# A change to a kernel

A Trainium2 kernel in raw Bass. Each change is traced through the code before it is run; then its result is given, and at the end why.

## The inputs

From the reference program:

~~~python
D_MODEL = 1024
BATCH = 1
SEQ = 512
DEPTH = 2
N_A_LAYERS = DEPTH // 2
N_B_LAYERS = DEPTH - N_A_LAYERS
RET_HEADS = 4
RET_QK_DIM = D_MODEL // RET_HEADS
RET_V_DIM = 2 * RET_QK_DIM
RET_CHUNK = 128
DIFF_HEAD_DIM = 64
DIFF_HEADS = D_MODEL // (2 * DIFF_HEAD_DIM)
Q_BLOCK = 128
D_FF = ((8 * D_MODEL // 3 + 127) // 128) * 128
CONV_WIDTH = 3
ROPE_BASE = 10000.0
EPS = 1e-6
N_MIXERS = 2
N_CONV_LAYERS = (DEPTH + N_MIXERS - 1) // N_MIXERS
N_NSA_LAYERS = DEPTH // N_MIXERS
CONV_WIDTH_2 = 31
N_HEADS = 16
HEAD_DIM = 64
N_KV = 4
GROUP = N_HEADS // N_KV
ROT_DIM = HEAD_DIM // 4
ROPE_THETA = 500000.0
CMP_LEN = 32
CMP_STRIDE = 16
CMP_HIDDEN = 256
SEL_LEN = 64
SEL_TOPK = 16
WINDOW = 512
D_FF_2 = 2816
FFN_CONV_WIDTH = 3
PROJ_SIZES = (N_HEADS * HEAD_DIM,) + (N_KV * HEAD_DIM,) * 6 + (3 * N_HEADS,)
PROJ_COLS = sum(PROJ_SIZES)
_drawn_inputs = setup_inputs
def setup_inputs(seed=0):
    out = dict(first_inputs(seed))
    for name, value in second_inputs(seed + 1).items():
        if name != "x":
            out[name + "_2"] = value
    return out
def setup_inputs(seed=0):
    import zlib
    import numpy as np
    out = dict(_drawn_inputs(seed))
    spreads = {}
    factors = {'kv_norm': 2.99,
     'b_norm_pre': 4.516,
     'b_norm_post': 5.005,
     'b_subln': 4.434,
     'ffn_norm_post': 2.83,
     'mix_norm_g_2': 3.315,
     'conv_b_pw1_2': 8.0,
     'conv_b_dw_2': 4.732,
     'conv_ln_g_2': 3.366,
     'conv_ln_b_2': 8.0,
     'conv_b_pw2_2': 5.994,
     'nsa_q_norm_2': 8.0,
     'nsa_kc_norm_2': 8.0,
     'nsa_ks_norm_2': 8.0,
     'nsa_kw_norm_2': 8.0,
     'nsa_pe_k_2': 8.0,
     'nsa_pe_v_2': 4.439,
     'ffn_b_dw_2': 7.938}
    for name, (base, spread) in spreads.items():
        noise = np.random.default_rng([zlib.crc32(name.encode()), seed]).standard_normal(out[name].shape)
        drawn = base * np.exp(spread * noise) if base else spread * noise
        out[name] = __import__('jax').numpy.asarray(drawn.astype(out[name].dtype))
    for name, factor in factors.items():
        out[name] = (out[name] * factor).astype(out[name].dtype)
    return out
~~~

## The kernel

This version passes the check below. Parts that the changes do not touch are left out, as marked.

~~~python
import math
from contextlib import ExitStack, contextmanager
import numpy as np
import concourse.bass as bass
from concourse import mybir
F32 = mybir.dt.float32
F32R = mybir.dt.float32r
ALU = mybir.AluOpType
ACT = mybir.ActivationFunctionType
AX_X = mybir.AxisListType.X
P = 128
T = 512
TB = T // P
D = 1024
DC = D // P
F = 2816
FC = F // P
EPS = 1e-6
BIG = -1e30
LN, SILU, SIGMOID = "natural_log_exp_and_others", "silu_and_others", "sigmoid_and_others"
UC = 8
RH, RDK, RDV = 4, 256, 512
# ... lines 23 to 27 left out
NH, NG, HD = 16, 4, 64
# ... lines 29 to 31 left out
HID = 256
# ... lines 33 to 35 left out
        self.n, self.base, self.was = 0, 0, None
    def take(self):
        n, self.n = self.n, self.n + 1
        return n % 2, self.base + n // 2
# ... lines 40 to 42 left out
        self.base = self.base + i * (per // 2)
    def leave(self, rounds, per):
        n, self.base = self.was
# ... lines 46 to 48 left out
    def __init__(self, sem=None):
        self.sem, self.n, self.base, self.was = sem, 0, 0, None
    def next(self):
        self.n += 1
        return self.base + self.n
    def last(self):
        return self.base + self.n
    def enter(self, i, per):
        self.was = (self.n, self.base)
        self.base = self.base + i * per
    def leave(self, rounds, per):
        n, self.base = self.was
# ... lines 61 to 63 left out
def rounds(eng, count, *counted):
    with eng.Fori(0, count) as i:
        for counter, per in counted:
            counter.enter(i, per)
        yield i
    for counter, per in counted:
        counter.leave(count, per)
PARAM_ROWS = (
# ... lines 72 to 80 left out
PARAM_AT = {}
# ... lines 82 to 85 left out
NPARAM = _at
PARAM_TILES = (NPARAM + P - 1) // P
# ... lines 88 to 93 left out
RET_TABLE = 2 * T + RH * T
# ... lines 95 to 101 left out
    half = HD // 8
# ... lines 103 to 141 left out
        done = 0
# ... lines 143 to 148 left out
ROW_DMAS = 8 + sum((PARAM_AT[n] % P + r - 1) // P + 1 for n, r in PARAM_ROWS[:-4])
def program(nc, a, out, first=0, last=len(PHASES) - 1):
    run = [first <= n <= last for n in range(len(PHASES))]
    with ExitStack() as ctx:
        def sb(name, shape, dt=F32):
            return ctx.enter_context(nc.sbuf_tensor(name, shape, dt))
        def sem(name):
            return ctx.enter_context(nc.semaphore(name))
        x = sb("x", [P, DC, T])
        raw = [sb(f"raw{s}", [P, UC, P]) for s in range(2)]
        w_hi = [sb(f"w_hi{s}", [P, UC, P], F32R) for s in range(2)]
        w_lo = [sb(f"w_lo{s}", [P, UC, P], F32R) for s in range(2)]
        const = sb("const", [P, NCONST])
        params = sb("params", [P, PARAM_TILES * P])
        eps = sb("eps", [P, 1])
        sq = [sb(f"sq{s}", [P, T]) for s in range(2)]
        acc = sb("acc", [P, T])
        log_ms = sb("log_ms", [P, T])
        rs = sb("rs", [P, T])
        y = [sb(f"y{s}", [P, T]) for s in range(2)]
        xh = sb("xh", [P, DC, T], F32R)
        xl = sb("xl", [P, DC, T], F32R)
        dif_sm = sb("dif_sm", [P, 32])
        def c_(name):
            return const[:, CONST_AT[name]:CONST_AT[name] + P]
# ... lines 174 to 176 left out
        base = -(-nc.sbuf_base // 32) * 32
# ... lines 178 to 183 left out
            def place(self, name, shape, dt=F32):
                t = nc.alloc_sbuf_tensor_at(name, shape, dt, offset=base + self.at)
                self.at += -(-4 * int(np.prod(shape[1:])) // 32) * 32
                assert self.at <= room - 64, (name, self.at, room)
                return t
        KB = 1024
        m = Map()
# ... lines 191 to 196 stand in the diff
        ffn_hT = Map(m.at).place("ffn_hT", [P, DC, T])
        ffn_g = m.place("ffn_g", [P, T])
        ffn_u = m.place("ffn_u", [P, T])
# ... lines 200 to 205 left out
        ret_hi = m.place("ret_hi", [P, RH * RDV // P, T], F32R)
        ret_lo = m.place("ret_lo", [P, RH * RDV // P, T], F32R)
        ret_hT = Map(m.at).place("ret_hT", [P, DC, T])
        ret_tab = m.place("ret_tab", [P, RET_TABLE])
        ret_raw = m.place("ret_raw", [P, 2, T])
        ret_q = m.place("ret_q", [P, 2, T])
# ... lines 212 to 220 stand in the diff
        att_hi = m.place("att_hi", [P, AH, T], F32R)
        att_lo = m.place("att_lo", [P, AH, T], F32R)
        dif_hT = Map(m.at).place("dif_hT", [P, DC, T])
# ... lines 224 to 233 left out
        dif_lp, dif_lq = acc[:, 0:4 * 64], acc[:, 4 * 64:6 * 64].rearrange("p (o c) -> p o c", o=2)
        lam_sum, lam_exp, neg_lam, sub_g = dif_sm[:, 0:2], dif_sm[:, 2:4], dif_sm[:, 4:5], dif_sm[:, 5:6]
# ... lines 236 to 283 left out
        lin = [ctx.enter_context(nc.psum_tensor(f"lin{s}", [P, T], F32)) for s in range(2)]
        stat = ctx.enter_context(nc.psum_tensor("stat", [P, T], F32))
        trp = ctx.enter_context(nc.psum_tensor("trp", [P, TB, P], F32))
        att = ctx.enter_context(nc.psum_tensor("att", [P, 4, T], F32))
        raw_full = [sem(f"raw_full{s}") for s in range(2)]
        slot_taken = sem("slot_taken")
        hi_done = [sem(f"hi_done{s}") for s in range(2)]
        lo_done = [sem(f"lo_done{s}") for s in range(2)]
        unit_done = [sem(f"unit_done{s}") for s in range(2)]
        bank_free = [sem(f"bank_free{s}") for s in range(2)]
        x_ready = sem("x_ready")
        x_seen = sem("x_seen")
        sq_ready = sem("sq_ready")
        sq_used = sem("sq_used")
# ... lines 298 to 300 left out
        rs_ready = sem("rs_ready")
        y_ready = sem("y_ready")
        xh_ready = sem("xh_ready")
        xl_ready = sem("xl_ready")
        t_ready = sem("t_ready")
        h_ready = sem("h_ready")
        const_in = sem("const_in")
        x_landed = sem("x_landed")
        rows_in = sem("rows_in")
        tr_done = sem("tr_done")
        par_done = sem("par_done")
        xo_done = sem("xo_done")
        out_done = sem("out_done")
        eps_set = sem("eps_set")
# ... lines 315 to 330 stand in the diff
        d_lp = sem("d_lp")
        d_lam = sem("d_lam")
# ... lines 333 to 423 left out
        def broad(tile):
            return tile[:, :, :].rearrange("p (c h) n -> p c (h n)", h=4)
        def w_cols(w, k0, kc, n):
            rows_ = w[k0 * P:(k0 + kc) * P, n:n + P] if isinstance(n, int) else w[k0 * P:(k0 + kc) * P, bass.ds(n, P)]
            return rows_.rearrange("(c p) n -> p c n", p=P)
        block = ctx.enter_context(nc.Block())
        @block.sync
        def _(sp):
            units = Turns()
            def load(src, kc=UC):
                s, t = units.take()
                sp.wait_ge(lo_done[s], t + 1)
                sp.sem_inc(slot_taken, 1)
                sp.dma_start(raw[s][:, 0:kc, :], src).then_inc(raw_full[s], 16)
            def project(w, kcs, outputs, column=0):
                with rounds(sp, outputs // 2, (units, 2 * len(kcs))) as i:
                    for o in range(2):
                        for n, kc in enumerate(kcs):
# ... lines 442 to 451 stand in the diff
                    load(w_cols(w_up, 0, UC, i * P))
                    load(w_cols(w_up, 0, UC, i * P + F))
                project(w_down, (8, 8, 6), DC)
# ... lines 455 to 523 left out
        def _(pool):
            pre, upd = Tally(), Tally()
            pool.memset(eps[:, :], EPS).then_inc(eps_set, 1)
            def low_parts(hi=xh, lo=xl):
                for c in range(DC):
                    n = pre.next()
                    pool.wait_ge(xh_ready, n)
                    pool.tensor_tensor(lo[:, c, :], y[c % 2][:, :], hi[:, c, :].bitcast(F32), ALU.subtract).then_inc(xl_ready, 1)
            def add_update():
                for c in range(DC):
                    pool.wait_ge(t_ready, upd.next())
                    pool.tensor_tensor(x[:, c, :], x[:, c, :], y[c % 2][:, :], ALU.add).then_inc(x_ready, 1)
            def elsewhere(counter):
# ... lines 537 to 543 stand in the diff
                elsewhere(upd)
            if run[2]:
                elsewhere(pre)
                elsewhere(pre)
# ... lines 548 to 551 left out
            if run[4]:
                low_parts()
                for c in range(DC):
                    for k in range(1, POOL_TAPS):
                        pool.wait_ge(c_scaled, c * POOL_TAPS + k + 1)
                        first_ = con_x[:, 0, :] if k == 1 else con_p[:, c % 2, :]
# ... lines 558 to 576 left out
        def _(pe):
# ... lines 578 to 594 left out
            def output(hi, lo, kcs, fresh=None, cols=T, sums=False):
                b, t = banks.take()
                pe.wait_ge(bank_free[b], t + 1)
                for n, kc in enumerate(kcs):
                    unit(lin[b][:, 0:cols], hi, lo, UC * n, kc, n == 0, n == len(kcs) - 1,
                         None if fresh is None else lambda k, n=n: fresh(UC * n + k), sums)
                return b
            def sum_square(start, stop):
                v = squares.next()
                pe.wait_ge(sq_ready, v)
                pe.matmul(stat[:, :], c_("ones"), sq[(squares.n - 1) % 2][:, :], start=start, stop=stop).then_inc(sq_used, 1)
            def norm_x(copies=1):
                for c in range(DC):
                    sum_square(c == 0, c == DC - 1)
                first_ = pre.n
                for c in range(DC * copies):
                    pre.next()
                return lambda k: (xl_ready, first_ + k + 1)
            def project(hi, lo, kcs, outputs, fresh=None):
                with rounds(pe, outputs // 2, (units, 2 * len(kcs)), (banks, 2)):
                    for o in range(2):
                        output(hi, lo, kcs, fresh if o == 0 else None)
            def sum_acc():
                for c in range(DC):
# ... lines 619 to 666 stand in the diff
                pe.wait_ge(sq_ready, v)
                pe.matmul(dst[:, 0:cols], c_("halves"), sq[(squares.n - 1) % 2][:, 0:cols], start=True, stop=True).then_inc(sq_used, 1)
            def partners(dst, src, count):
                pe.wait_ge(n_yn, count)
                pe.matmul(dst, c_("swap"), src, start=True, stop=True).then_inc(n_sw, 1)
            def nsa():
                NC = NG * NCMP
                first_ = pre.n
# ... lines 675 to 996 left out
            def ffn(post, summed):
                first_ = pre.n
# ... lines 999 to 1004 left out
                with rounds(pe, FC - 1, (units, 2), (banks, 2)):
                    output(xh, xl, (UC,))
                    output(xh, xl, (UC,))
                n_ffn[0] += 1
                done_ = n_ffn[0] * FC
                project(ffn_hi, ffn_lo, (8, 8, 6), DC, lambda k: (f_lo, done_ - FC + k + 1))
# ... lines 1011 to 1032 stand in the diff
                ffn(True, False)
            if run[2]:
                diff()
# ... lines 1036 to 1055 left out
        def _(act):
            units, banks, squares, rss, accs = Turns(), Turns(), Tally(), Tally(), Tally()
            pre, upd, ys = Tally(), Tally(), Tally()
            def split_next(last_ones=False, twice=False):
                split(*multiplied(), last_ones, twice)
            def multiplied():
                s, t = units.take()
                act.wait_ge(unit_done[s], t + 1)
                return s, t
# ... lines 1065 to 1072 left out
            def square(src, scale=1.0, cols=T, apart=False):
                v = squares.next()
                if squares.n > 2 or not isinstance(v, int):
                    act.wait_ge(sq_used, v - 2)
                if apart:
                    act.sem_inc(x_seen, 1)
                act.activation(sq[(squares.n - 1) % 2][:, 0:cols], src, ACT.Square, scale=scale).then_inc(sq_ready, 1)
            def inverse_rms(n, src=None, cols=T, dst=rs):
                v = rss.next()
                src = stat if src is None else src
                act.activation(log_ms[:, 0:cols], src[:, 0:cols], ACT.Ln, scale=1.0 / n, bias=eps[:, :]).then_inc(ln_done, 1)
                act.wait_ge(ln_done, v)
                act.activation(dst[:, 0:cols], log_ms[:, 0:cols], ACT.Exp, scale=-0.5).then_inc(rs_ready, 1)
            def gained_x(c, value, gain, g0):
                act.wait_ge(x_ready, value)
                act.sem_inc(x_seen, 1)
                act.activation(xh[:, at(c), :], x[:, at(c), :], ACT.Copy, scale=col(gain, c + g0)).then_inc(xh_ready, 1)
                pre.next()
                square(x[:, at(c), :], apart=not isinstance(c, int))
            def norm_x(his=(xh,)):
                act.preload_act_table_set(LN)
                for c in range(DC):
                    act.wait_ge(x_ready, upd.n * DC + c + 1)
                    square(x[:, c, :])
                act.wait_ge(sq_used, squares.last())
                inverse_rms(D)
                for hi in his:
                    for c in range(DC):
# ... lines 1101 to 1108 stand in the diff
                        split_next(no_more and o * nu + n >= 2 * nu - 2)
                    b, t = banks.take()
                    square(lin[b][:, :])
                    act.activation(hT[:, k, :] if isinstance(k, int) else hT[:, bass.ds(k, 1), :], lin[b][:, :], ACT.Copy).then_inc(bank_free[b], 1)
# ... lines 1113 to 1128 left out
            def residual_out(nu, final=False, then=None):
# ... lines 1130 to 1142 left out
                if final:
                    for o in range(2 * nu):
                        split_next(o >= 2 * nu - 2)
                for o in range(DC):
# ... lines 1147 to 1195 stand in the diff
                act.preload_act_table_set(LN)
                def x_rms():
                    act.wait_ge(sum_done, accs.next())
# ... lines 1199 to 1202 left out
                def k_rms(i):
                    act.wait_ge(sq_used, squares.last() if i == 3 else squares.last() - 1)
# ... lines 1205 to 1216 left out
                def place_v(i):
                    act.wait_ge(n_vr, i + 1)
                    src = (trp[:, :, :], stat[:, :].rearrange("p (k q) -> p k q", q=P))[i % 2]
                    act.activation(v_all[:, :, i // 2, (i % 2) * P:(i % 2 + 1) * P], src, ACT.Copy).then_inc(n_v, 1)
# ... lines 1221 to 1406 left out
            def diff(final):
# ... lines 1408 to 1445 left out
                def place(n):
                    b = n % TB
                    if b == 0 and n:
                        act.wait_ge(d_pv, n // TB)
                    act.wait_ge(d_tr, n + 1)
                    act.activation(dif_pt[:, 0:b + 1, b * P:(b + 1) * P], trp[:, 0:b + 1, :], ACT.Copy).then_inc(d_pt, 1)
# ... lines 1452 to 1483 left out
                        banks.take()
                    place(n)
# ... lines 1486 to 1492 stand in the diff
                    act.wait_ge(sq_used, squares.last())
                else:
# ... lines 1495 to 1499 left out
                width = 2 * FC if kind == 1 else FC
                with rounds(act, FC, (units, 2), (banks, 2), (f_n, 1)) as i:
                    n = f_n.next()
                    for u in range(2):
                        split_next()
                        banks.take()
                        if u == 0 or kind == 1:
                            act.wait_ge(f_h[u], n)
                            act.activation((ffn_g, ffn_u)[u][:, :], ffn_h[u][:, :], ACT.Identity,
                                           scale=col(cw, i + ((layer * 3 + 2) * width + u * FC)),
                                           bias=col(cb, i + (layer * width + u * FC))).then_inc(f_cu[u], 1)
                        if u == 0:
                            act.wait_ge(f_cv[0], n)
                            act.activation(ffn_s[:, :], ffn_g[:, :], ACT.Silu).then_inc(f_silu, 1)
                    act.wait_ge(f_prod, n)
                    act.activation(ffn_hi[:, bass.ds(i, 1), :], ffn_p[:, :], ACT.Copy).then_inc(f_hi, 1)
                if kind == 1:
                    project_out(ffn_hT, 3, final, ("kv_norm", 0) if layer == 0 else None, between=(3, 5))
                    upd.next()
                else:
# ... lines 1520 to 1541 stand in the diff
            if run[2]:
                diff(last == 2)
# ... lines 1544 to 1549 left out
            if run[6]:
                act.wait_ge(x_ready, (upd.n + 1) * DC)
# ... lines 1552 to 1556 left out
        def _(dve):
# ... lines 1558 to 1570 left out
            def norm_x(gain, g0):
                for c in range(DC):
                    squares.next()
                dve.wait_ge(rs_ready, rss.next())
                scaled(gain, g0)
# ... lines 1576 to 1585 left out
            def add_square():
                v = squares.next()
                dve.wait_ge(sq_ready, v)
                dve.wait_ge(sq_used, v - 1)
                dve.tensor_tensor(acc[:, :], acc[:, :], sq[(squares.n - 1) % 2][:, :], ALU.add).then_inc(sq_used, 1)
# ... lines 1591 to 1636 left out
            def residual_out(nu, bias=None, final=False, then=None):
# ... lines 1638 to 1653 left out
                if then is not None:
                    dve.memset(acc[:, :], 0.0).then_inc(acc_zero, 1)
# ... lines 1656 to 1661 left out
                    for o in range(2):
                        one(o, i * 2 + o, False)
                if final:
# ... lines 1665 to 1724 stand in the diff
                def scaled_out(dst, ready, value):
                    b, _t = banks.take()
                    s, t = units.n % 2, units.base + units.n // 2
                    dve.wait_ge(unit_done[s], t + 1)
                    dve.tensor_tensor(dst, lin[b][:, :], n_rs[:, :], ALU.mult).then_inc(ready, 1)
                    dve.wait_ge(ready, value)
                    dve.sem_inc(bank_free[b], 1)
# ... lines 1732 to 2072 left out
            def ffn(kind, layer, final):
# ... lines 2074 to 2116 left out
                else:
                    residual_out(3, None, final, ("mix_norm_g_2", DC) if layer == 0 else None)
            n_u = [0]
            upd_t = Tally()
# ... lines 2121 to 2135 stand in the diff
                ffn(1, 0, last == 1)
            if run[2]:
                diff(last == 2)
# ... lines 2139 to 2172 left out
~~~

## The check

Each version is built for the chip and then run in the instruction-level simulator with its race detector on. The run must end, and the outputs must be finite and agree with the reference within bounds. A version can fail by a data race, a semaphore race, a deadlock, NaN or inf, wrong values, a read of memory that it has not written, or a refusal by the build. The simulator fills memory that was never written with NaN and refuses most reads of bytes that still belong to an earlier tile.

## Change 1, to the kernel above

~~~diff
--- before.py
+++ after.py
@@ -191,6 +191,8 @@
         x_in = m.place("x_in", [P, TB, D])
         rows = m.place("rows", [P, PARAM_TILES, P])
         x_out = m.place("x_out", [P, TB, D])
+        gain_rows = m.place("gain_rows", [DC, P])
+        gain_cols = m.place("gain_cols", [P, DC])
         m = Map()
         ffn_hi = m.place("ffn_hi", [P, FC, T], F32R)
         ffn_lo = m.place("ffn_lo", [P, FC, T], F32R)
@@ -212,9 +214,10 @@
         ret_k = m.place("ret_k", [P, 2, T])
         ret_v = m.place("ret_v", [P, TB, RDV])
         ret_g = m.place("ret_g", [P, RDV // P, T])
-        ret_o = m.place("ret_o", [P, RDV // P, T])
+        ret_m = m.place("ret_m", [P, 2, T])
         ret_s23 = [m.place(f"ret_s{j}", [P, T - j * P]) for j in (2, 3)]
-        ret_m = ret_o
+        ret_rs = m.place("ret_rs", [P, T])
+        ret_rc = m.place("ret_rc", [P, TB])
         ret_s = [ret_raw[:, 0, :], ret_raw[:, 1, 0:T - P], ret_s23[0][:, :], ret_s23[1][:, :]]
         RC = RDV // P
         m = Map()
@@ -315,16 +318,24 @@
         rot_products = sem("rot_products")
         rot_half = sem("rot_half")
         f_tap = [sem(f"f_tap1_{n}") for n in "gu"]
+        gain_in = sem("gain_in")
+        gain_tr = sem("gain_tr")
+        gain_set = sem("gain_set")
         r_tab = sem("r_tab")
+        r_scaled = sem("r_scaled")
+        r_rms = sem("r_rms")
+        r_rt = sem("r_rt")
+        r_col = sem("r_col")
         r_raw = sem("r_raw")
         r_rot = sem("r_rot")
-        r_vt = sem("r_vt")
         r_v = sem("r_v")
+        r_gr = sem("r_gr")
         r_g = sem("r_g")
         r_s = sem("r_s")
         r_sd = sem("r_sd")
         r_pv = sem("r_pv")
-        r_o = sem("r_o")
+        r_sum = sem("r_sum")
+        r_og = sem("r_og")
         r_p = sem("r_p")
         r_hi = sem("r_hi")
         r_lo = sem("r_lo")
@@ -442,10 +453,22 @@
                             load(w_cols(w, UC * n, kc, i * (2 * P) + (o * P + column)), kc)
             def retention():
                 w = a["a_w_in"][0]
-                with rounds(sp, RH, (units, 12)) as h:
-                    for base_, width in ((0, RDK), (RH * RDK, RDK), (2 * RH * RDK, RDV), (2 * RH * RDK + RH * RDV, RDV)):
-                        for c in range(width // P):
-                            load(w_cols(w, 0, UC, h * width + (base_ + c * P)))
+                for h in range(RH):
+                    for n in range(4):
+                        load(w_cols(w, 0, UC, h * RDK + (n // 2) * RH * RDK + (n % 2) * P))
+                        if h == 0 and n == 1:
+                            for dst, src in row_dmas(a, rows):
+                                sp.dma_start(dst, src).then_inc(rows_in, 16)
+                            sp.dma_start(ret_tab[:, :], a["ret_table"]).then_inc(r_tab, 16)
+                            sp.dma_start(dif_lp, a["b_lambda"][0].rearrange("r c -> (r c)").partition_broadcast(P)).then_inc(d_lp, 16)
+                    for u in range(4):
+                        s, t = units.take()
+                        sp.wait_ge(lo_done[s], t + 1)
+                        sp.sem_inc(slot_taken, 1)
+                        sp.dma_start(broad(raw[s]), w[u * 2 * P:(u + 1) * 2 * P, 2 * RH * RDK + h * RDV:2 * RH * RDK + (h + 1) * RDV].rearrange(
+                            "(c p) n -> p c n", p=P)).then_inc(raw_full[s], 16)
+                    for c in range(RC):
+                        load(w_cols(w, 0, UC, 2 * RH * RDK + RH * RDV + h * RDV + c * P))
                 project(a["a_w_out"][0], (8, 8), DC)
             def ffn(w_up, w_down):
                 with rounds(sp, FC, (units, 2)) as i:
@@ -537,7 +560,7 @@
                 for c in range(DC):
                     counter.next()
             if run[0]:
-                low_parts()
+                elsewhere(pre)
                 elsewhere(upd)
             if run[1]:
                 elsewhere(pre)
@@ -619,48 +642,98 @@
                     squares.next()
                 pe.wait_ge(sq_used, squares.last())
                 pe.matmul(stat[:, :], c_("ones"), acc[:, :], start=True, stop=True).then_inc(sum_done, 1)
+            def turn_x(c):
+                pe.wait_ge(x_landed, 16 * (c // 4 + 1))
+                if c >= 4:
+                    pe.wait_ge(x_ready, c - 3)
+                for b in range(TB):
+                    done = pe.transpose(att[:, c % 4, b * P:(b + 1) * P], x_in[:, b, c * P:(c + 1) * P], c_("ident"))
+                done.then_inc(tr_done, 1)
+            def turn_params(r0, r1):
+                for r in range(r0, r1):
+                    n = min(P, NPARAM - r * P)
+                    done = pe.transpose(trp[:, r % 4, 0:n], rows[0:n, r, :], c_("ident")[0:n, 0:n])
+                done.then_inc(tr_done, 1)
             def retention():
-                xs = norm_x()
-                vt, vd, gs = Tally(), Tally(), Tally()
-                with rounds(pe, RH, (units, 12), (banks, 12), (squares, RC), (heads, 1), (vt, RC), (vd, RC),
-                            (r_scores, TB), (r_outs, RC)):
-                    h = heads.next()
-                    for n in range(4):
-                        output(xh, xl, (UC,), xs if n == 0 else None)
-                    def turn_v(c):
-                        pe.wait_ge(r_raw, h * 8 - 8 + 4 + c + 1)
-                        v = vt.next()
-                        pe.wait_ge(r_v, v)
+                first_ = pre.n
+                for c in range(DC):
+                    pre.next()
+                two = [(units.take(), banks.take()) for _ in range(2)]
+                def chunk(which, c):
+                    (s, t), (b, bt) = two[which]
+                    if c == 0:
+                        pe.wait_ge(lo_done[s], t + 2)
+                        pe.wait_ge(bank_free[b], bt + 1)
+                    pe.wait_ge(xl_ready, first_ + c + 1)
+                    pe.matmul(lin[b][:, :], w_hi[s][:, c, :], xh[:, c, :], start=c == 0, stop=False)
+                    pe.matmul(lin[b][:, :], w_hi[s][:, c, :], xl[:, c, :], start=False, stop=False)
+                    done = pe.matmul(lin[b][:, :], w_lo[s][:, c, :], xh[:, c, :], start=False, stop=c == DC - 1)
+                    if c == DC - 1:
+                        done.then_inc(unit_done[s], 1)
+                for c in range(DC + 3):
+                    if 4 + c < DC:
+                        turn_x(4 + c)
+                    if c < DC:
+                        chunk(0, c)
+                        sum_square(c == 0, c == DC - 1)
+                    if c >= 3:
+                        chunk(1, c - 3)
+                def values(h):
+                    for u in range(4):
+                        s, t = units.take()
+                        pe.wait_ge(lo_done[s], t + 2)
+                        if h and u == 0:
+                            pe.wait_ge(r_og, h * RC)
+                        for c in range(2):
+                            k = 2 * u + c
+                            for b in range(TB):
+                                tok = slice(b * P, (b + 1) * P)
+                                pe.matmul(att[:, b, :], xh[:, k, tok], broad(w_hi[s])[:, c, :], start=k == 0, stop=False)
+                                pe.matmul(att[:, b, :], xl[:, k, tok], broad(w_hi[s])[:, c, :], start=False, stop=False)
+                                done = pe.matmul(att[:, b, :], xh[:, k, tok], broad(w_lo[s])[:, c, :], start=False, stop=k == DC - 1)
+                        done.then_inc(unit_done[s], 1)
+                for h in range(RH):
+                    if h:
+                        output(xh, xl, (UC,))
+                        output(xh, xl, (UC,))
+                    else:
+                        pe.wait_ge(rows_in, ROW_DMAS * 16)
+                        pe.wait_ge(gain_set, 1)
+                        turn_params(0, 4)
+                    output(xh, xl, (UC,))
+                    if h == 0:
+                        pe.wait_ge(par_done, 1)
+                        turn_params(4, PARAM_TILES)
+                    output(xh, xl, (UC,))
+                    if h == 0:
+                        pe.wait_ge(par_done, 2)
+                        pe.wait_ge(r_rms, 1)
                         for b in range(TB):
-                            done = pe.transpose(trp[:, b, :], ret_raw[:, c % 2, b * P:(b + 1) * P], c_("ident"))
-                        done.then_inc(r_vt, 1)
-                    for c in range(RC):
-                        output(xh, xl, (UC,))
-                        if c:
-                            turn_v(c - 1)
+                            done = pe.transpose(trp[:, b, :], ret_rs[:, b * P:(b + 1) * P], c_("ident"))
+                        done.then_inc(r_rt, 1)
+                    values(h)
                     output(xh, xl, (UC,))
-                    turn_v(RC - 1)
-                    output(xh, xl, (UC,))
-                    pe.wait_ge(r_rot, h * 2)
+                    pe.wait_ge(r_rot, 2 * h + 2)
+                    pe.wait_ge(r_v, TB * (h + 1))
                     for j in range(TB):
                         for d in range(2):
                             done = pe.matmul(att[:, j, 0:T - j * P], ret_k[:, d, j * P:(j + 1) * P], ret_q[:, d, j * P:],
                                              start=d == 0, stop=d == 1)
                         done.then_inc(r_s, 1)
                     output(xh, xl, (UC,))
+                    pe.wait_ge(r_sd, TB * (h + 1))
                     for c in range(RC):
-                        pe.wait_ge(r_v, h * RC + 1)
                         for j in range(TB):
-                            pe.wait_ge(r_sd, h * TB) if c == 0 and j == 0 else None
                             done = pe.matmul(att[:, c, j * P:], ret_v[:, j, c * P:(c + 1) * P], ret_s[j],
                                              start=j == 0, stop=j == TB - 1)
                         done.then_inc(r_pv, 1)
                     output(xh, xl, (UC,))
+                    output(xh, xl, (UC,))
                     for c in range(RC):
-                        sum_square(c == 0, c == RC - 1)
-                    for c in range(RC):
-                        vd.next(), r_scores.next(), r_outs.next()
-                project(ret_hi, ret_lo, (8, 8), DC, lambda k: (r_lo, (RH * RC)))
+                        squares.next()
+                    pe.wait_ge(sq_used, squares.last())
+                    pe.matmul(stat[:, :], c_("ones"), acc[:, :], start=True, stop=True).then_inc(r_sum, 1)
+                project(ret_hi, ret_lo, (8, 8), DC, lambda k: (r_lo, k + 1))
                 sum_acc()
             def head_sums(dst, cols=T):
                 v = squares.next()
@@ -1011,22 +1084,10 @@
                 if post:
                     sum_acc()
             pe.wait_ge(const_in, 16)
-            for c in range(DC):
-                if c == 0:
-                    pe.wait_ge(x_landed, 16)
-                if c >= 4:
-                    pe.wait_ge(x_ready, c - 3)
-                for b in range(TB):
-                    done = pe.transpose(att[:, c % 4, b * P:(b + 1) * P], x_in[:, b, c * P:(c + 1) * P], c_("ident"))
-                done.then_inc(tr_done, 1)
-            pe.wait_ge(rows_in, ROW_DMAS * 16)
-            for r in range(PARAM_TILES):
-                n = min(P, NPARAM - r * P)
-                if r % 4 == 0 and r:
-                    pe.wait_ge(par_done, 1)
-                done = pe.transpose(trp[:, r % 4, 0:n], rows[0:n, r, :], c_("ident")[0:n, 0:n])
-                if r % 4 == 3 or r == PARAM_TILES - 1:
-                    done.then_inc(tr_done, 1)
+            pe.wait_ge(gain_in, 16)
+            pe.transpose(trp[:, 0, 0:DC], gain_rows[:, :], c_("ident")[0:DC, 0:DC]).then_inc(gain_tr, 1)
+            for c in range(4):
+                turn_x(c)
             if run[0]:
                 retention()
             if run[1]:
@@ -1101,8 +1162,8 @@
                         pre.next()
                         act.wait_ge(y_ready, ys.next())
                         act.activation(hi[:, c, :], y[c % 2][:, :], ACT.Copy).then_inc(xh_ready, 1)
-            def project_out(hT, nu, final=False, then=None, first=0, between=()):
-                if not first:
+            def project_out(hT, nu, final=False, then=None, first=0, between=(), table=True):
+                if table:
                     act.preload_act_table_set(LN)
                 def one(o, k, no_more):
                     for n in range(nu):
@@ -1147,49 +1208,74 @@
                     banks.take()
             heads = Tally()
             def retention(final):
-                norm_x()
-                with rounds(act, RH, (units, 12), (banks, 12), (squares, RC), (rss, 1), (heads, 1)) as i:
-                    h = heads.next()
-                    def bank_out(dst, func, ready, value):
-                        s, t = multiplied()
-                        b, _t = banks.take()
-                        act.activation(dst, lin[b][:, :], func).then_inc(ready, 1)
-                        split(s, t)
-                        act.wait_ge(ready, value)
-                        act.sem_inc(bank_free[b], 1)
-                    for n in range(4):
-                        if n == 2:
-                            act.wait_ge(r_rot, h * 2 - 1)
-                        bank_out(ret_raw[:, n % 2, :], ACT.Copy, r_raw, (h - 1) * 8 + n + 1)
-                    def place_v(c):
-                        act.wait_ge(r_vt, (h - 1) * RC + c + 1)
-                        act.activation(ret_v[:, :, c * P:(c + 1) * P], trp[:, :, :], ACT.Copy).then_inc(r_v, 1)
+                act.preload_act_table_set(LN)
+                for c in range(DC):
+                    act.wait_ge(x_ready, c + 1)
+                    act.activation(xh[:, c, :], x[:, c, :], ACT.Copy, scale=gain_cols[:, c:c + 1]).then_inc(xh_ready, 1)
+                    pre.next()
+                    square(x[:, c, :])
+                n_raw_ = Tally()
+                def raw_out(dst):
+                    s, t = multiplied()
+                    b, _t = banks.take()
+                    act.activation(dst, lin[b][:, :], ACT.Copy).then_inc(r_raw, 1)
+                    split(s, t)
+                    act.wait_ge(r_raw, n_raw_.next())
+                    act.sem_inc(bank_free[b], 1)
+                def gate(h, c):
+                    split_next()
+                    banks.take()
+                    act.wait_ge(r_gr, h * RC + c + 1)
+                    act.activation(ret_g[:, c, :], ret_g[:, c, :], ACT.Silu).then_inc(r_g, 1)
+                for h in range(RH):
+                    if h:
+                        act.wait_ge(r_pv, h * RC)
+                    raw_out(ret_raw[:, 0, :])
+                    raw_out(ret_raw[:, 1, :])
+                    if h == 0:
+                        act.wait_ge(sq_used, squares.last())
+                        inverse_rms(D, dst=ret_rs)
+                        act.wait_ge(rs_ready, rss.last())
+                        act.sem_inc(r_rms, 1)
+                        act.preload_act_table_set(SILU)
+                        act.wait_ge(tr_done, DC + 1)
+                        act.activation(params[:, 0:4 * P], trp[:, :, :], ACT.Copy).then_inc(par_done, 1)
+                    act.wait_ge(r_rot, 2 * h + 1)
+                    raw_out(ret_raw[:, 0, :])
+                    if h == 0:
+                        act.wait_ge(tr_done, DC + 2)
+                        act.activation(params[:, 4 * P:NPARAM], trp[:, :, :].rearrange("p b n -> p (b n)")[:, 0:NPARAM - 4 * P], ACT.Copy).then_inc(par_done, 1)
+                        act.wait_ge(par_done, 2)
+                    raw_out(ret_raw[:, 1, :])
+                    if h == 0:
+                        act.wait_ge(r_rt, 1)
+                        act.activation(ret_rc[:, :], trp[:, :, 0], ACT.Copy).then_inc(r_col, 1)
+                        act.wait_ge(r_col, 1)
+                    for u in range(3):
+                        split_next()
+                    s, t = multiplied()
+                    for b in range(TB):
+                        act.activation(ret_v[:, b, :], att[:, b, :], ACT.Copy, scale=ret_rc[:, b:b + 1]).then_inc(r_v, 1)
+                    split(s, t)
+                    gate(h, 0)
+                    gate(h, 1)
                     for c in range(RC):
-                        if c == 0:
-                            act.wait_ge(r_rot, h * 2)
-                        bank_out(ret_raw[:, c % 2, :], ACT.Copy, r_raw, (h - 1) * 8 + 5 + c)
-                        if c:
-                            place_v(c - 1)
-                    bank_out(ret_g[:, 0, :], ACT.Silu, r_g, (h - 1) * RC + 1)
-                    place_v(RC - 1)
-                    bank_out(ret_g[:, 1, :], ACT.Silu, r_g, (h - 1) * RC + 2)
-                    bank_out(ret_g[:, 2, :], ACT.Silu, r_g, (h - 1) * RC + 3)
+                        act.wait_ge(r_pv, h * RC + c + 1)
+                        square(att[:, c, :])
+                    gate(h, 2)
+                    gate(h, 3)
+                    act.preload_act_table_set(LN)
+                    act.wait_ge(r_sum, h + 1)
+                    inverse_rms(RDV)
+                    if h == 0:
+                        act.wait_ge(d_lam, 2)
+                        act.activation(lam_exp, lam_sum, ACT.Exp).then_inc(d_lam, 1)
+                    if h + 1 < RH:
+                        act.preload_act_table_set(SILU)
                     for c in range(RC):
-                        act.wait_ge(r_pv, (h - 1) * RC + c + 1)
-                        act.activation(ret_o[:, c, :], att[:, c, :], ACT.Copy).then_inc(r_o, 1)
-                    bank_out(ret_g[:, 3, :], ACT.Silu, r_g, (h - 1) * RC + 4)
-                    act.preload_act_table_set(LN)
-                    for c in range(RC):
-                        act.wait_ge(r_o, (h - 1) * RC + c + 1)
-                        square(ret_o[:, c, :])
-                    act.wait_ge(sq_used, squares.last())
-                    inverse_rms(RDV)
-                    for c in range(RC):
-                        act.wait_ge(r_p, (h - 1) * 2 * RC + 2 * c + 2)
-                        act.activation(ret_hi[:, bass.ds(i * RC + c, 1), :], y[c % 2][:, :], ACT.Copy).then_inc(r_hi, 1)
-                act.wait_ge(d_lam, 2)
-                act.activation(lam_exp, lam_sum, ACT.Exp).then_inc(d_lam, 1)
-                project_out(ret_hT, 2, final, ("ffn_norm_pre", 0))
+                        act.wait_ge(r_p, h * RC + c + 1)
+                        act.activation(ret_hi[:, h * RC + c, :], y[c % 2][:, :], ACT.Copy).then_inc(r_hi, 1)
+                project_out(ret_hT, 2, final, ("ffn_norm_pre", 0), table=False)
                 upd.next()
             def nsa(final):
                 NC = NG * NCMP
@@ -1486,7 +1572,7 @@
                 out_square(AH - 1, att[:, 0, :])
                 out_rms()
                 out_high(AH - 1)
-                project_out(dif_hT, 1, final, ("ffn_norm_pre", DC), 2)
+                project_out(dif_hT, 1, final, ("ffn_norm_pre", DC), 2, table=False)
                 upd.next()
             def ffn(kind, layer, final):
                 if kind == 1:
@@ -1520,22 +1606,19 @@
                     residual_out(3, final, ("mix_norm_g_2", DC) if layer == 0 else None)
                     upd.next()
             f_n = Tally()
+            act.dma_start(gain_rows[:, :], a["a_norm_pre"].rearrange("o (c p) -> (o c) p", p=P)).then_inc(gain_in, 16)
             act.dma_start(const[:, :], a["const"]).then_inc(const_in, 16)
-            act.dma_start(x_in[:, :, :], a["x"][0].rearrange("(b p) d -> p b d", p=P)).then_inc(x_landed, 16)
-            for dst, src in row_dmas(a, rows):
-                act.dma_start(dst, src).then_inc(rows_in, 16)
-            act.dma_start(dif_lp, a["b_lambda"][0].rearrange("r c -> (r c)").partition_broadcast(P)).then_inc(d_lp, 16)
+            for half in range(2):
+                cols = slice(half * T, (half + 1) * T)
+                act.dma_start(x_in[:, :, cols], a["x"][0][:, cols].rearrange("(b p) d -> p b d", p=P)).then_inc(x_landed, 16)
+            act.wait_ge(gain_tr, 1)
+            act.activation(gain_cols[:, :], trp[:, 0, 0:DC], ACT.Copy).then_inc(gain_set, 1)
             for s in range(2):
                 act.wait_ge(raw_full[s], 16)
                 act.activation(w_hi[s][:, :, :], raw[s][:, :, :], ACT.Copy).then_inc(hi_done[s], 1)
-            act.wait_ge(tr_done, DC + 1)
-            act.activation(params[:, 0:4 * P], trp[:, :, :], ACT.Copy).then_inc(par_done, 1)
-            act.wait_ge(tr_done, DC + 2)
-            act.activation(params[:, 4 * P:NPARAM], trp[:, :, :].rearrange("p b n -> p (b n)")[:, 0:NPARAM - 4 * P], ACT.Copy).then_inc(par_done, 1)
-            act.wait_ge(par_done, 2)
+            act.wait_ge(gain_set, 1)
             act.wait_ge(eps_set, 1)
             if run[0]:
-                act.dma_start(ret_tab[:, :], a["ret_table"]).then_inc(r_tab, 16)
                 retention(last == 0)
             if run[1]:
                 ffn(1, 0, last == 1)
@@ -1665,60 +1748,80 @@
                     for o in range(2):
                         one(o, DC - 2 + o, True)
                 upd.next()
-            heads = Tally()
-            ret_chain = Tally()
             def retention(final):
-                norm_x("a_norm_pre", 0)
-                dve.wait_ge(d_lp, 16)
-                lp = dif_lp.rearrange("p (m o c) -> p m o c", m=2, o=2)
-                dve.tensor_tensor(dif_lq, lp[:, :, 0, :], lp[:, :, 1, :], ALU.mult).then_inc(d_lam, 1)
-                dve.wait_ge(d_lam, 1)
-                dve.tensor_reduce(lam_sum, dif_lq, AX_X, ALU.add).then_inc(d_lam, 1)
-                dve.wait_ge(r_tab, 16)
-                with rounds(dve, RH, (units, 12), (squares, RC), (rss, 1), (heads, 1), (ret_chain, 8)) as i:
-                    h = heads.next()
-                    for dst, turn in ((ret_q, 0), (ret_k, 1)):
-                        split_next()
-                        split_next()
-                        dve.wait_ge(r_raw, (h - 1) * 8 + 2 * turn + 2)
-                        cos, sin = ret_tab[:, 0:T], ret_tab[:, T:2 * T]
-                        for half, (f0, f1, op) in enumerate(((cos, sin, ALU.subtract), (sin, cos, ALU.add))):
-                            dve.tensor_tensor(ret_m[:, 0, :], ret_raw[:, 0, :], f0, ALU.mult).then_inc(rot_products, 1)
-                            dve.tensor_tensor(ret_m[:, 1, :], ret_raw[:, 1, :], f1, ALU.mult).then_inc(rot_products, 1)
-                            ret_chain.next()
-                            dve.wait_ge(rot_products, ret_chain.next())
-                            done = dve.tensor_tensor(dst[:, half, :], ret_m[:, 0, :], ret_m[:, 1, :], op)
-                            if half:
-                                done.then_inc(r_rot, 1)
-                            else:
-                                done.then_inc(rot_half, 1)
-                                dve.wait_ge(rot_half, (h - 1) * 2 + turn + 1)
-                        dve.wait_ge(r_rot, (h - 1) * 2 + turn + 1)
-                    for c in range(RC):
-                        split_next()
+                for c in range(DC):
+                    squares.next()
+                cos, sin = ret_tab[:, 0:T], ret_tab[:, T:2 * T]
+                def rotate(dst, n):
+                    dve.wait_ge(r_raw, 2 * n + 2)
+                    for half, (f0, f1, op) in enumerate(((cos, sin, ALU.subtract), (sin, cos, ALU.add))):
+                        if half:
+                            dve.wait_ge(rot_half, n + 1)
+                        dve.tensor_tensor(ret_m[:, 0, :], ret_raw[:, 0, :], f0, ALU.mult).then_inc(rot_products, 1)
+                        dve.tensor_tensor(ret_m[:, 1, :], ret_raw[:, 1, :], f1, ALU.mult).then_inc(rot_products, 1)
+                        dve.wait_ge(rot_products, 4 * n + 2 * half + 2)
+                        done = dve.tensor_tensor(dst[:, half, :], ret_m[:, 0, :], ret_m[:, 1, :], op)
+                        done.then_inc(r_rot if half else rot_half, 1)
+                    dve.wait_ge(r_rot, n + 1)
+                def gate(h, c):
+                    b, _t = banks.take()
+                    s, t = units.n % 2, units.base + units.n // 2
+                    dve.wait_ge(unit_done[s], t + 1)
+                    dve.tensor_tensor(ret_g[:, c, :], lin[b][:, :], ret_rs[:, :], ALU.mult).then_inc(r_gr, 1)
+                    dve.wait_ge(r_gr, h * RC + c + 1)
+                    dve.sem_inc(bank_free[b], 1)
+                    split_next()
+                def low(h, c):
+                    dve.wait_ge(r_hi, h * RC + c + 1)
+                    dve.tensor_tensor(ret_lo[:, h * RC + c, :], y[c % 2][:, :], ret_hi[:, h * RC + c, :].bitcast(F32), ALU.subtract).then_inc(r_lo, 1)
+                for h in range(RH):
                     split_next()
                     split_next()
-                    for j in range(TB):
-                        dve.wait_ge(r_s, (h - 1) * TB + j + 1)
-                        dve.tensor_tensor(ret_s[j], att[:, j, 0:T - j * P], ret_tab[:, bass.ds(i * T + 2 * T, T - j * P)], ALU.mult).then_inc(r_sd, 1)
+                    for _ in range(4):
+                        banks.take()
+                    if h == 0:
+                        dve.wait_ge(rs_ready, rss.next())
+                        dve.wait_ge(r_tab, 16)
+                        dve.tensor_tensor(cos, cos, ret_rs[:, :], ALU.mult).then_inc(r_scaled, 1)
+                        dve.tensor_tensor(sin, sin, ret_rs[:, :], ALU.mult).then_inc(r_scaled, 1)
+                        dve.wait_ge(r_scaled, 2)
+                    rotate(ret_q, 2 * h)
                     split_next()
                     split_next()
+                    rotate(ret_k, 2 * h + 1)
+                    if h == 0:
+                        dve.wait_ge(d_lp, 16)
+                        lp = dif_lp.rearrange("p (m o c) -> p m o c", m=2, o=2)
+                        dve.tensor_tensor(dif_lq, lp[:, :, 0, :], lp[:, :, 1, :], ALU.mult).then_inc(d_lam, 1)
+                        dve.wait_ge(d_lam, 1)
+                        dve.tensor_reduce(lam_sum, dif_lq, AX_X, ALU.add).then_inc(d_lam, 1)
+                        dve.wait_ge(d_lam, 2)
+                        dve.wait_ge(par_done, 2)
+                    for u in range(4):
+                        split_next()
+                    gate(h, 0)
+                    for j in range(TB):
+                        dve.wait_ge(r_s, h * TB + j + 1)
+                        dve.tensor_tensor(ret_s[j], att[:, j, 0:T - j * P], ret_tab[:, (2 + h) * T:(3 + h) * T - j * P], ALU.mult).then_inc(r_sd, 1)
+                    gate(h, 1)
+                    first_, second = squares.next(), squares.next()
+                    dve.wait_ge(sq_ready, second)
+                    dve.tensor_tensor(acc[:, :], sq[0][:, :], sq[1][:, :], ALU.add).then_inc(sq_used, 2)
+                    add_square()
+                    add_square()
+                    gate(h, 2)
+                    gate(h, 3)
+                    for c in range(RC):
+                        dve.wait_ge(r_g, h * RC + c + 1)
+                        dve.tensor_tensor(ret_g[:, c, :], att[:, c, :], ret_g[:, c, :], ALU.mult).then_inc(r_og, 1)
                     dve.wait_ge(rs_ready, rss.next())
-                    for _ in range(RC):
-                        squares.next()
                     for c in range(RC):
-                        if c >= 2:
-                            dve.wait_ge(r_lo, (h - 1) * RC + c - 1)
-                        dve.tensor_tensor(y[c % 2][:, :], ret_o[:, c, :], rs[:, :], ALU.mult).then_inc(r_p, 1)
-                        dve.wait_ge(r_p, (h - 1) * 2 * RC + 2 * c + 1)
-                        dve.tensor_tensor(y[c % 2][:, :], y[c % 2][:, :], ret_g[:, c, :], ALU.mult).then_inc(r_p, 1)
+                        dve.wait_ge(r_og, h * RC + c + 1)
+                        dve.tensor_tensor(y[c % 2][:, :], ret_g[:, c, :], rs[:, :], ALU.mult).then_inc(r_p, 1)
                         if c:
-                            low(i, h, c - 1)
-                    low(i, h, RC - 1)
+                            low(h, c - 1)
+                    low(h, RC - 1)
                 project_out(ret_hT, 2, "a_norm_post", 0, final, ("ffn_norm_pre", 0))
-            def low(i, h, c):
-                dve.wait_ge(r_hi, (h - 1) * RC + c + 1)
-                dve.tensor_tensor(ret_lo[:, bass.ds(i * RC + c, 1), :], y[c % 2][:, :], ret_hi[:, bass.ds(i * RC + c, 1), :].bitcast(F32), ALU.subtract).then_inc(r_lo, 1)
             def nsa(final):
                 NC = NG * NCMP
                 cos, sin = n_tabs[:, 0:T], n_tabs[:, T:2 * T]
@@ -2121,15 +2224,20 @@
             for s in range(2):
                 dve.sem_inc(lo_done[s], 1)
                 dve.sem_inc(bank_free[s], 1)
-            dve.sem_inc(r_v, 1)
+            for s in range(2):
+                dve.wait_ge(hi_done[s], 1)
+                dve.tensor_tensor(w_lo[s][:, :, :], raw[s][:, :, :], w_hi[s][:, :, :].bitcast(F32), ALU.subtract).then_inc(lo_done[s], 1)
+            def first_low(c):
+                dve.wait_ge(xh_ready, pre.next())
+                dve.scalar_tensor_tensor(xl[:, c, :], x[:, c, :], gain_cols[:, c:c + 1], xh[:, c, :].bitcast(F32),
+                                         ALU.mult, ALU.subtract).then_inc(xl_ready, 1)
             for c in range(DC):
                 dve.wait_ge(tr_done, c + 1)
                 dve.tensor_copy(x[:, c, :], att[:, c % 4, :]).then_inc(x_ready, 1)
+                if c:
+                    first_low(c - 1)
+            first_low(DC - 1)
             upd.next()
-            for s in range(2):
-                dve.wait_ge(hi_done[s], 1)
-                dve.tensor_tensor(w_lo[s][:, :, :], raw[s][:, :, :], w_hi[s][:, :, :].bitcast(F32), ALU.subtract).then_inc(lo_done[s], 1)
-            dve.wait_ge(par_done, 2)
             if run[0]:
                 retention(last == 0)
             if run[1]:
~~~

### Trace

1. Hunks in order.
- Map: adds `gain_rows` [8,128] and `gain_cols` [128,8] after `x_out`; `ret_o` becomes `ret_m` [P,2,T]; adds `ret_rs`, `ret_rc`.
- Semaphores: gain_*, r_scaled, r_rms, r_rt, r_col, r_gr, r_sum, r_og added; r_vt, r_o removed.
- SP: retention unrolled; row, table and lambda DMAs move here; V weights load as [128,2,512] through `broad`.
- Pool: `low_parts()` becomes `elsewhere(pre)`.
- PE: `turn_x`, `turn_params`, chunk interleave, V computed directly in `att`, sums through `acc`.
- ACT: `table` argument; new retention; prologue with gains and two x halves.
- DVE: new retention; first low parts by `scalar_tensor_tensor`.

2. Space. Bytes per partition: `ret_hi` and `ret_lo` 32768 each, `ret_tab` (1024+2048)*4=12288, `ret_raw` to `ret_k` 4096 each (12288), `ret_v` 8192, `ret_g` 8192, `ret_m` 4096, `ret_s23` 1024+512, `ret_rs` 2048, `ret_rc` 32. That replaces 8192 by 6176, so it shrinks. The first map: `x_in` 16384, rows a few KiB, `x_out` 16384, gain_rows 512, gain_cols 32; far below the retention map unless hidden offsets matter.

3. Overlap of maps. Does retention's map overwrite `x_in`, `rows` or `gain_cols` while live? In the old code the x load and row loads finished before retention, but `ret_tab` was loaded by ACT after par_done. Now `ret_tab` is loaded at h=0, n=1 on SP right after rows. If `m` starts at 0 for both, ret_hi covers bytes 0 to 32767: `x_in` at 0..16383, `rows` after it (PARAM_TILES between 5 and 8, at most 4096), then `x_out` to about 36 KiB and `gain_cols` about 37 KiB. These lie in ret_hi and ret_lo (32768..65535). `ret_tab` begins at 65536. So the early ret_tab write is clear of them. `ret_raw` is at 77824. The first ret_hi write comes after all transposes of x and rows, through r_p. `ret_lo` over gain_cols: the last gain_cols reads are ACT's xh and DVE's first_low, both long before. The early Map lines 200 to 205 could shift the start but are not printed.

4. Is `dif_lp` in `acc` safe? `acc[:,0:256]` is written by DMA and read by DVE at h=0 after rotate, `d_lam` 2 waited. `dif_lq` is acc[:,256:384]. The acc write at h=0 follows in DVE order with the wait. `lam_exp` waits `d_lam` 2. Closed.

5. PE prologue. `gain_in` 16 and `const_in` 16, transpose [8,128] to trp[:,0,0:8] with a fp32 identity [8,8]. ACT copies to gain_cols, `gain_set` 1. `gain_rows` is [8,128]; source rearrange "o (c p) -> (o c) p" gives [8,128]. The ACT order is DMA starts, then `wait gain_tr 1`, then w_hi copies of raw_full. PE `turn_x(0..3)` needs `x_landed`: c=0..3 need 16, but two DMAs share one semaphore. The columns 0..511 are half 0 and x_landed ≥16 is awaited while both halves are in flight.

6. Can `x_landed` ≥ 16 be met by increments of both DMAs? Both are issued back to back from ACT with no wait between, each `then_inc(x_landed, 16)`. The DMA skill page on why a DMA increments by 16 says that two DMAs in flight sharing one semaphore let a wait for the first pass before it has fully landed, because the second's early engine completions fill the count; and completion is not FIFO per issuing engine. PE's wait is `16 * (c // 4 + 1)`: for c=0..3 it is 16, an intermediate value with a total of 32. Half 1's increments can meet it while half 0 is partly absent.

7. Does other code use intermediate waits on shared DMA semaphores? `raw_full[s]` has one in flight per slot, since the load waits lo_done of the earlier use. `rows_in` waits the full ROW_DMAS*16. `const_in` and `gain_in` are separate. So the `x_landed` pattern is singular among printed lines. Does anything order half 0 before half 1? ACT has nothing between the two dma_start calls; no wait. Nothing closes it.

8. DVE and PE early flow for deadlock. DVE seeds lo_done and bank_free 1, then waits hi_done; lo_done becomes 2. PE `turn_x(4+c)` waits x_ready c+1, and chunk(0,c) waits xl_ready c+1. ACT xh(c) waits x_ready c+1; DVE first_low(c) follows x_ready(c+2). For c=0 PE: turn_x(4) needs x_ready 1; chunk 0 needs xl_ready 1, which needs x copy 1 (tr_done 2), already done. For c=3: turn_x(7), xl_ready 4 needs tr_done 5, done at turn_x(4). sum_square(c) needs sq_ready; ACT's square c needs sq_used c-1. Flow progresses. `tr_done` 8 then 9 and 10 for params: matches DC+1 and DC+2.

9. PE units: `two` takes slots 0 and 1; SP's load of unit 2 needs lo_done[0] 2 and ret waits `t + 1`; PE waits lo_done t+2. ACT's raw_out(0) waits unit_done[0], then r_raw 1, then splits the next unit. In h=0 the third output needs bank_free[0] 2, given by ACT. ACT then waits `sq_used` 8 and `tr_done` 9; PE turn_params needs rows_in and gain_set; rows DMAs are issued on SP after load 1, which is not blocked. ACT `r_rot` 1 needs r_tab and rs_ready. No cycle.

10. `trp` bank. The gain column sits there; turn_params(0,4) waits gain_set, turn_params(4,..) waits par_done 1, ret_rs transpose waits par_done 2 and r_rms. Each rewrite follows its reader. `att` is four banks: values(h) waits r_og 4h; at h=0 the att reads by DVE copies finished before, known through xl_ready 8. Scores wait r_v and r_rot; PV waits r_sd. ACT squares and DVE products on att[c]: the DVE product waits r_g, which for c=0 may be early, but DVE's add_square waits on sq_ready 4 precede it, so ACT has read att. Closed.

11. V scale: the transpose of ret_rs gives rs by token in every column, and trp[:, :, 0] is [P,4]; ret_v scale by `ret_rc` is correct. q and k are scaled through cos and sin, gate through ret_rs. xh carries gain only. Four groups run in four different att banks, each with one start. `final` stop at k=7. Values sound.

12. `stat` reuse: the sum matmul at head end follows sq_used; the earlier rms read precedes ACT's later work, and PE reaches r_sum after DVE's adds of ACT squares. `acc` rewritten next head after rs_ready. `y` reuse: r_p c=2 follows low(0)... DVE at c=2 has run low(0) after r_p c=1, so y[0]'s reader ACT is done through r_hi and the low read is earlier on the same engine. The DVE write-after-read order is in FIFO order.

13. Weighing. No deadlock or value fault is certain. The one unclosed place is `pe.wait_ge(x_landed, 16 * (c // 4 + 1))` against two unordered DMAs on one semaphore. It is the first wait PE makes after the gain transpose, so it is met before everything else. A checker would name it a semaphore race, since different increments can meet the wait. The remaining doubt is whether the detector takes the two transfers of one queue as ordered. The forecast is a semaphore race.

Verdict before the run: it fails with a semaphore race (chance of passing: 22 in 100).

### Result

The version failed with a semaphore race.

~~~text
SemaphoreRace: PE (I-1354) waits for semaphore $125 x_landed >= 16, which can be met by Activation (I-7938) (incremented it to 16) and also by Activation (I-7939) (incremented it to 32): on hardware the wait may pass after either.
~~~

## Trying a fix

Steps 6 and 13 found this. PE I-1354 is the wait in `turn_x` for `x_landed` >= 16; Activation I-7938 and I-7939 are the two half loads of `x_in`, reaching 16 and 32. Nothing orders them. Each half needs its own count, which keeps both loads in flight together.

~~~diff
--- before.py
+++ after.py
@@ -319,4 +319,5 @@
         rot_half = sem("rot_half")
         f_tap = [sem(f"f_tap1_{n}") for n in "gu"]
+        x_landed_hi = sem("x_landed_hi")
         gain_in = sem("gain_in")
         gain_tr = sem("gain_tr")
@@ -644,5 +645,5 @@
                 pe.matmul(stat[:, :], c_("ones"), acc[:, :], start=True, stop=True).then_inc(sum_done, 1)
             def turn_x(c):
-                pe.wait_ge(x_landed, 16 * (c // 4 + 1))
+                pe.wait_ge((x_landed, x_landed_hi)[c // 4], 16)
                 if c >= 4:
                     pe.wait_ge(x_ready, c - 3)
@@ -1611,5 +1612,5 @@
             for half in range(2):
                 cols = slice(half * T, (half + 1) * T)
-                act.dma_start(x_in[:, :, cols], a["x"][0][:, cols].rearrange("(b p) d -> p b d", p=P)).then_inc(x_landed, 16)
+                act.dma_start(x_in[:, :, cols], a["x"][0][:, cols].rearrange("(b p) d -> p b d", p=P)).then_inc((x_landed, x_landed_hi)[half], 16)
             act.wait_ge(gain_tr, 1)
             act.activation(gain_cols[:, :], trp[:, 0, 0:DC], ACT.Copy).then_inc(gain_set, 1)
~~~

Chunks 0 to 3 read only columns 0 to 511 and wait for the full 16 of the first load; chunks 4 to 7 do the same with the second. Each semaphore has a single producer, so no other increment can meet either wait. One more semaphore is taken, and the total depends on left-out lines. The larger risk is a later fault that this early stop hid, such as DVE's bank count entering left-out phases. A pass is more likely than not. Chance of passing: 77 in 100.

The patched version failed with a data race.

~~~text
RaceCondition: Single-core race (core 0)
WRITE(y0) without proper synchronization with prior op READ(y0) which is DVE instruction #64, but this WRITE is only synchronized with DVE instructions through #62.
Prior Instruction I-11064 : DVE TensorTensor wait:S[r_hi]>=1 out=[dt.float32r@ret_lo_65_set:[[8192, 128], [1, 512]]] in=[dt.float32@y0_set:[[512, 128], [1, 512]], dt.float32@ret_hi_64_set:[[8192, 128], [1, 512]]] op=AluOpType.subtract  update:S[r_lo]++1
Current Instruction I-11066 : DVE TensorTensor wait:S[r_og]>=3 out=[dt.float32@y0_set:[[512, 128], [1, 512]]] in=[dt.float32@ret_g_72_set+1024:[[2048, 128], [1, 512]], dt.float32@rs_set:[[512, 128], [1, 512]]] op=AluOpType.mult  update:S[r_p]++1
~~~

### A second try, on top of the first

The first fault is gone; the run reached another that it hid. Prior I-11064 (DVE #64) is `low(0, 0)`, reading `y0` after `r_hi` >= 1. Current I-11066 is the product for c = 2, writing `y0` after `r_og` >= 3. DVE is known finished only through #62, the c = 0 product behind ACT's `r_hi`; `r_og` tells of still older products. Queue order is no completion, so step 12's FIFO argument fails. Change 1 set this off by dropping the old wait on `r_lo` for c >= 2. It must return with h now counted from 0: `low(h, c - 2)` brings `r_lo` to `h * RC + c - 1`. The same wait covers `y1` at c = 3. Across heads, DVE's waits on its own later `rot_products` cover both buffers.

~~~diff
--- before.py
+++ after.py
@@ -1819,4 +1819,6 @@
                     for c in range(RC):
                         dve.wait_ge(r_og, h * RC + c + 1)
+                        if c >= 2:
+                            dve.wait_ge(r_lo, h * RC + c - 1)
                         dve.tensor_tensor(y[c % 2][:, :], ret_g[:, c, :], rs[:, :], ALU.mult).then_inc(r_p, 1)
                         if c:
~~~

At h = 0, c = 2 the wait is for 1, given by `low(0, 0)`; at c = 3 it is for 2, given by `low(0, 1)`. Both come earlier in DVE's own order and depend only on ACT copies whose `r_p` counts are already due, so no cycle arises. The run had only come to the end of the first head, so the later heads, the output projection and the left-out phases after it may still hold a fault. A pass is somewhat more likely than not. Chance of passing: 72 in 100.

The patched version passed the check.

The pass confirms that `x_landed_hi` and the returned `r_lo` wait clear both reported faults; the run of the first try already showed the semaphore race gone. Both are cured, and the two half loads still overlap, at the price of one more semaphore. The wait holds the products for c = 2 and 3 until earlier low parts complete. The patched version was not run on a chip. No other printed place shows either slip.

## Why change 1 failed

The rule for the semaphore is in the Trainium skill's page on DMA: a transfer's increment is up to sixteen separate completions, and two transfers in flight on one semaphore can fill each other's count. Before the change there was one `x_in` transfer and one wait for 16. The later wait for 32, for c from 4 to 7, was the full total and sound.

The second fault was hidden behind the first. An overwrite of a buffer needs a wait or an explicit drain that shows a compute instruction's earlier read finished, on the same engine too, since the check does not take queue order as completion. The old kernel had such a wait on `r_lo` for `c >= 2`, and the change dropped it.

By the DMA page a chip could be harmed by the first fault: PE could transpose columns of the first half before they land, giving a wrong `x`. What the missing `r_lo` wait does on a chip is not shown by these runs. Not run on a chip.

The trace in hindsight. Steps 5 to 7 decided the first failure: step 5 found two transfers on one semaphore, step 6 the intermediate wait, step 7 that no printed wait orders the halves.

Step 9 gives a false order: `raw_out` calls `split(s, t)` before its wait on `r_raw`, not after it. The finding of no cycle does not depend on this order.

Step 10 has one false number: "DVE's add_square waits on sq_ready 4". Eight squares of the x norm are counted first, so at h=0 the last wait is for 12, and for 12 + 4h in later heads; the ordering it argues still holds.

Step 12 missed the second fault. It rests the reuse of `y[0]` on "FIFO order", and the first try's run refuted that: the write at `c == 2` directly follows the read in `low(h, 0)` with no wait on `r_lo`. The patched version restores the wait and passes. The step should have compared the loop with the old one, where the diff shows the wait deleted.

Step 13's "The one unclosed place" is therefore false as well. Its doubt, whether the detector takes two transfers of one queue as ordered, is settled by the first message for the increments of these two loads on `x_landed`: it does not. Step 3 rested partly on the unprinted lines 200 to 205, as it said.

To carry over. When one DMA is split into several that share a semaphore, check every wait for less than the total of the transfers in flight: unless something orders them, only the full total says that a given part has landed. When a loop is rewritten, account for each wait that the diff deletes: for this check, queue order on one engine does not show that a compute instruction's earlier read of a buffer has finished before the buffer is overwritten; some wait, direct or through a later instruction, or an explicit drain must show it.
